# A change to a kernel

A Trainium2 kernel in raw Bass for eight cores. Each change is traced through the code before it is run; then its result is given, and at the end why.

## The reference

~~~python
import math
import jax, jax.numpy as jnp
from jax import lax
import numpy as np
D_MODEL = 1024
BATCH = 4
SEQ = 4096
DEPTH = 2
D_MIX = D_MODEL
N_MIXERS = 4
D_GROUP = D_MIX // N_MIXERS
HEADS_PER_MIXER = 4
HEAD_DIM = D_GROUP // HEADS_PER_MIXER
CHUNK = 128
CONF_KERNEL = 31
POOL_WINDOWS = (2, 4, 8, 16)
SHORT_KERNEL = 3
N_EXPERTS = 16
N_EXPERT_GROUPS = 4
EXPERTS_PER_GROUP = N_EXPERTS // N_EXPERT_GROUPS
TOP_K = 2
D_EXPERT = 512
D_IN_GMLP = 2 * D_GROUP
D_IN_CONF = 2 * D_GROUP
D_IN_POOL = D_GROUP
D_IN_SCONV = 3 * D_GROUP
D_IN = D_IN_GMLP + D_IN_CONF + D_IN_POOL + D_IN_SCONV
ALPHA = (2 * DEPTH) ** 0.25
BETA = (8 * DEPTH) ** -0.25
LN_EPS = 1e-5
RMS_EPS = 1e-6
kernel_name = "hybrid_gmlp_conformer_pool_shortconv_sharedrouter_moe"
def layer_norm(x, g, b):
    xf = x.astype(jnp.float32)
    mu = jnp.mean(xf, -1, keepdims=True)
    var = jnp.mean(jnp.square(xf - mu), -1, keepdims=True)
    y = (xf - mu) * lax.rsqrt(var + LN_EPS)
    return (y * g.astype(jnp.float32) + b.astype(jnp.float32)).astype(x.dtype)
def group_rms_norm(y, g):
    B_, S_, _ = y.shape
    yf = y.astype(jnp.float32).reshape(B_, S_, N_MIXERS, D_GROUP)
    yf = yf * lax.rsqrt(jnp.mean(jnp.square(yf), -1, keepdims=True) + RMS_EPS)
    return (yf.reshape(B_, S_, D_MIX) * g.astype(jnp.float32)).astype(y.dtype)
def causal_depthwise_conv(x, w):
    K, C = w.shape
    return lax.conv_general_dilated(
        x, w[:, None, :].astype(x.dtype), window_strides=(1,),
        padding=[(K - 1, 0)], dimension_numbers=('NWC', 'WIO', 'NWC'),
        feature_group_count=C)
def spatial_gating_mixer(z, ln_g, ln_b, w_s, b_s):
    u, v = jnp.split(z, 2, axis=-1)
    v = layer_norm(v, ln_g, ln_b)
    B_, S_, _ = v.shape
    v = v.reshape(B_, S_ // CHUNK, CHUNK, HEADS_PER_MIXER, HEAD_DIM)
    mask = jnp.tril(jnp.ones((CHUNK, CHUNK), dtype=bool))
    w = jnp.where(mask, w_s, 0).astype(v.dtype)
    s = jnp.einsum('hts,bnshd->bnthd', w, v) + b_s.T[:, :, None].astype(v.dtype)
    return u * s.reshape(B_, S_, D_GROUP)
def conformer_conv_mixer(z, dw_w, dw_b, ln_g, ln_b, pw):
    a, g = jnp.split(z, 2, axis=-1)
    h = a * jax.nn.sigmoid(g)
    h = causal_depthwise_conv(h, dw_w) + dw_b.astype(h.dtype)
    h = jax.nn.silu(layer_norm(h, ln_g, ln_b))
    return h @ pw
def multiscale_pool_mixer(z, w_grp, scale):
    B_, S_, _ = z.shape
    G = len(POOL_WINDOWS)
    zg = z.astype(jnp.float32).reshape(B_, S_, G, HEAD_DIM)
    csum = jnp.pad(jnp.cumsum(zg, axis=1), ((0, 0), (1, 0), (0, 0), (0, 0)))
    windows = jnp.array(POOL_WINDOWS, dtype=jnp.int32)
    t = jnp.arange(S_, dtype=jnp.int32)[:, None]
    lo_idx = jnp.maximum(t + 1 - windows, 0)
    window_sum = csum[:, 1:] - csum[:, lo_idx, jnp.arange(G)]
    count = jnp.minimum(t + 1, windows).astype(jnp.float32)
    pooled = (window_sum / count[None, :, :, None] - zg).astype(z.dtype)
    y = jnp.einsum('bsgd,gde->bsge', pooled, w_grp).reshape(B_, S_, D_GROUP)
    return y * scale
def short_gated_conv_mixer(z, conv_w):
    b_gate, c_gate, h = jnp.split(z, 3, axis=-1)
    return b_gate * causal_depthwise_conv(c_gate * h, conv_w)
def hybrid_mixer(x, w_in, gm_ln_g, gm_ln_b, gm_w_s, gm_b_s, cf_dw_w, cf_dw_b,
                 cf_ln_g, cf_ln_b, cf_pw, pool_w, pool_scale, sc_w, mix_norm_g, w_o):
    z = x @ w_in
    o1 = D_IN_GMLP
    o2 = o1 + D_IN_CONF
    o3 = o2 + D_IN_POOL
    z_a, z_b, z_c, z_d = z[..., :o1], z[..., o1:o2], z[..., o2:o3], z[..., o3:]
    y = jnp.concatenate([
        spatial_gating_mixer(z_a, gm_ln_g, gm_ln_b, gm_w_s, gm_b_s),
        conformer_conv_mixer(z_b, cf_dw_w, cf_dw_b, cf_ln_g, cf_ln_b, cf_pw),
        multiscale_pool_mixer(z_c, pool_w, pool_scale),
        short_gated_conv_mixer(z_d, sc_w),
    ], axis=-1)
    return group_rms_norm(y, mix_norm_g) @ w_o
def grouped_moe(x, router_w, router_b, w_gate, w_up, w_down):
    B_, S_, D = x.shape
    xt = x.reshape(-1, D)
    logits = (xt @ router_w).astype(jnp.float32)
    sel = logits + router_b.astype(jnp.float32)
    grp = sel.reshape(-1, N_EXPERT_GROUPS, EXPERTS_PER_GROUP)
    grp_score = lax.top_k(grp, TOP_K)[0].sum(-1)
    best = jnp.argmax(grp_score, axis=-1)
    in_group = (jnp.arange(N_EXPERTS) // EXPERTS_PER_GROUP)[None, :] == best[:, None]
    masked = jnp.where(in_group, sel, -jnp.inf)
    _, idx = lax.top_k(masked, TOP_K)
    gates = jax.nn.softmax(jnp.take_along_axis(logits, idx, axis=-1), axis=-1)
    dense_gates = (jax.nn.one_hot(idx, N_EXPERTS, dtype=jnp.float32) * gates[..., None]).sum(1)
    y = jnp.zeros(xt.shape, jnp.float32)
    for e in range(N_EXPERTS):
        h = jax.nn.silu(xt @ w_gate[e]) * (xt @ w_up[e])
        y = y + dense_gates[:, e:e + 1] * (h @ w_down[e]).astype(jnp.float32)
    return y.astype(x.dtype).reshape(B_, S_, D)
def setup_inputs(seed: int = 0) -> dict:
    key = jax.random.key(seed)
    ks = jax.random.split(key, 24)
    L = DEPTH
    def nrm(k, shape, scale):
        return jax.random.normal(k, shape, jnp.float32) * scale
    return {
        "x": nrm(ks[0], (BATCH, SEQ, D_MODEL), 1.0),
        "w_in": nrm(ks[1], (L, D_MODEL, D_IN), D_MODEL ** -0.5),
        "gm_ln_g": 1.0 + nrm(ks[2], (L, D_GROUP), 0.02),
        "gm_ln_b": nrm(ks[3], (L, D_GROUP), 0.02),
        "gm_w_s": nrm(ks[4], (L, HEADS_PER_MIXER, CHUNK, CHUNK), CHUNK ** -0.5),
        "gm_b_s": 1.0 + nrm(ks[5], (L, HEADS_PER_MIXER, CHUNK), 0.02),
        "cf_dw_w": nrm(ks[6], (L, CONF_KERNEL, D_GROUP), CONF_KERNEL ** -0.5),
        "cf_dw_b": nrm(ks[7], (L, D_GROUP), 0.02),
        "cf_ln_g": 1.0 + nrm(ks[8], (L, D_GROUP), 0.02),
        "cf_ln_b": nrm(ks[9], (L, D_GROUP), 0.02),
        "cf_pw": nrm(ks[10], (L, D_GROUP, D_GROUP), D_GROUP ** -0.5),
        "pool_w": nrm(ks[11], (L, len(POOL_WINDOWS), HEAD_DIM, HEAD_DIM), HEAD_DIM ** -0.5),
        "pool_scale": 1.0 + nrm(ks[12], (L, D_GROUP), 0.02),
        "sc_w": nrm(ks[13], (L, SHORT_KERNEL, D_GROUP), SHORT_KERNEL ** -0.5),
        "mix_norm_g": 1.0 + nrm(ks[14], (L, D_MIX), 0.02),
        "w_o": nrm(ks[15], (L, D_MIX, D_MODEL), BETA * D_MIX ** -0.5),
        "ln1_g": 1.0 + nrm(ks[16], (L, D_MODEL), 0.02),
        "ln1_b": nrm(ks[17], (L, D_MODEL), 0.02),
        "router_w": nrm(ks[18], (D_MODEL, N_EXPERTS), D_MODEL ** -0.5),
        "router_b": nrm(ks[19], (N_EXPERTS,), 0.01),
        "exp_w_gate": nrm(ks[20], (L, N_EXPERTS, D_MODEL, D_EXPERT), D_MODEL ** -0.5),
        "exp_w_up": nrm(ks[21], (L, N_EXPERTS, D_MODEL, D_EXPERT), D_MODEL ** -0.5),
        "exp_w_down": nrm(ks[22], (L, N_EXPERTS, D_EXPERT, D_MODEL), BETA * D_EXPERT ** -0.5),
        "ln2_g": 1.0 + nrm(ks[23], (L, D_MODEL), 0.02),
        "ln2_b": nrm(jax.random.fold_in(ks[23], 1), (L, D_MODEL), 0.02),
    }
def reference(x, w_in, gm_ln_g, gm_ln_b, gm_w_s, gm_b_s, cf_dw_w, cf_dw_b, cf_ln_g,
              cf_ln_b, cf_pw, pool_w, pool_scale, sc_w, mix_norm_g, w_o, ln1_g, ln1_b,
              router_w, router_b, exp_w_gate, exp_w_up, exp_w_down, ln2_g, ln2_b):
    for l in range(DEPTH):
        m = hybrid_mixer(x, w_in[l], gm_ln_g[l], gm_ln_b[l], gm_w_s[l], gm_b_s[l],
                         cf_dw_w[l], cf_dw_b[l], cf_ln_g[l], cf_ln_b[l], cf_pw[l],
                         pool_w[l], pool_scale[l], sc_w[l], mix_norm_g[l], w_o[l])
        x = layer_norm(ALPHA * x + m, ln1_g[l], ln1_b[l])
        f = grouped_moe(x, router_w, router_b, exp_w_gate[l], exp_w_up[l], exp_w_down[l])
        x = layer_norm(ALPHA * x + f, ln2_g[l], ln2_b[l])
    return x
~~~

## The kernel

This version passes the check below. Parts that the changes do not touch are left out, as marked.

~~~python
from contextlib import ExitStack
import numpy as np
import concourse.bass as bass
import concourse.mybir as mybir
from concourse.bass_utils import run_bass_kernel_spmd
F32 = mybir.dt.float32
BF16 = mybir.dt.bfloat16
I32 = mybir.dt.int32
U32 = mybir.dt.uint32
ALU = mybir.AluOpType
AF = mybir.ActivationFunctionType
AX = mybir.AxisListType
_DSZ = {F32: 4, BF16: 2, I32: 4, U32: 4}
L = 2
D = 1024
# ... lines 16 to 19 left out
T = TM + HALO
NT = T // 128
NE = 16
DE = 512
NB = 512
ALPHA = float((2 * L) ** 0.25)
LN_EPS = 1e-5
RMS_EPS = 1e-6
BLOCKS = [(0, 128), (128, 512), (640, 512), (1152, 512), (1664, 384), (2048, 128)]
XW = D + 4
# ... lines 30 to 45 left out
def _pair_positions():
    def place(want):
        want = list(want)
# ... lines 49 to 51 left out
        def perms(xs):
            if not xs:
                yield []
            for i in range(len(xs)):
                for rest in perms(xs[:i] + xs[i + 1:]):
                    yield [xs[i]] + rest
        for pos in perms(want):
            if all(even([pos[k] for k, pr in enumerate(PAIRS) if e in pr]) for e in range(4)):
                return pos
# ... lines 61 to 66 stand in the diff
        self.h = handle
        self.dtype = dtype
        self.whole = whole
        self.entries = {}
# ... lines 71 to 86 left out
class Tile:
    def __init__(self, pool):
        self.pool = pool
        self.seq = None
        self.first = None
        self.last = None
        self.slot = None
        self.left = 0
        self.hist = {}
    def __call__(self, f0=0, f1=None, p0=0, p1=None, fn=None, dt=None):
        pl = self.pool
        if f1 is None:
            f1 = pl.F
        if p1 is None:
            p1 = pl.P
        assert 0 <= f0 < f1 <= pl.F and 0 <= p0 < p1 <= pl.P, (pl.name, f0, f1, p0, p1)
        return Ref(self, p0, p1, f0, f1, fn)
class Ref:
    __slots__ = ("tile", "p0", "p1", "f0", "f1", "fn")
    def __init__(self, tile, p0, p1, f0, f1, fn):
# ... lines 107 to 111 left out
        self.fn = fn
    def v(self, fn):
        g = self.fn
        return Ref(self.tile, self.p0, self.p1, self.f0, self.f1, fn if g is None else (lambda ap: fn(g(ap))))
# ... lines 116 to 128 left out
    def ap(self):
        a = self.buf.h[self.p0:self.p1, self.f0:self.f1]
        return a if self.fn is None else self.fn(a)
def _ov(a, b):
    return a[0] < b[1] and b[0] < a[1] and a[2] < b[3] and b[2] < a[3]
def _cov(o, i):
# ... lines 135 to 141 stand in the diff
        self.e = eng
        self.ticket = 0
        self.seen = {}
LAT = 0.14
DMA_BW = 0.34e6
DMA_LAT = 2.0
class Prog:
    def __init__(self, nc, st):
# ... lines 150 to 156 left out
        self.engs = [self.pe, self.act, self.dve, self.pool, self.sp]
        self.ops = []
        self.sems = {}
        for E in self.engs:
# ... lines 161 to 164 left out
        for E, n in ((self.sp, 24), (self.pool, 24)):
            for k in range(n):
                key = "d_%s%d" % (E.name, k)
                self.sems[key] = st.enter_context(nc.semaphore(key))
# ... lines 169 to 173 left out
    def sbpool(self, name, n, F, dt=F32, P=128):
        p = Pool(name, P, F, dt)
        for k in range(n):
            h = self.st.enter_context(self.nc.sbuf_tensor("s_%s%d" % (name, k), [P, F], dt))
            p.slots.append(Buf(h, dt, False))
        p.free = [(0.0, k) for k in range(n)]
        return p
    def sb(self, name, F, dt=F32, P=128):
        return Tile(self.sbpool(name, 1, F, dt, P))
    def dram(self, name, parts):
        p = Pool(name, 1, parts, F32)
# ... lines 185 to 191 stand in the diff
        o.w = list(w)
        o.r = list(r)
        o.dur = dur
        o.idx = len(self.ops)
        o.prio = o.idx + self.prio_shift
# ... lines 197 to 202 stand in the diff
        o.end = 0.0
        self.ops.append(o)
# ... lines 205 to 211 stand in the diff
                    if (wr or x.tile.pool.whole) and _ov(box, b):
                        for q in p:
                            if wr or q.E is not o.E:
                                preds[q.idx] = q
            for x in o.w:
                b = x.box
                for (box, wr), p in x.tile.hist.items():
                    if _ov(box, b):
                        for q in p:
                            preds[q.idx] = q
            preds.pop(o.idx, None)
            o.npred = len(preds)
            for q in preds.values():
                q.succ.append(o)
# ... lines 226 to 231 left out
            for x in o.r:
                h = x.tile.hist
                k = (x.box, False)
                h.setdefault(k, []).append(o)
# ... lines 236 to 238 left out
            o.tiles = list(seen.values())
            for t in o.tiles:
                t.left += 1
                if t.seq is None:
                    t.seq = t.pool.n_tiles
                    t.pool.n_tiles += 1
                    t.first = o.idx
                t.last = o.idx
    def spares(self):
        pools = {}
        for o in self.ops:
            for t in o.tiles:
                pools.setdefault(id(t.pool), (t.pool, {}))[1][id(t)] = t
        for p, ts in pools.values():
            ev = []
            for t in ts.values():
                ev.append((t.first, 1))
                ev.append((t.last + 0.5, -1))
# ... lines 257 to 262 left out
            assert p.spare >= 0, (p.name, most, len(p.slots))
    def schedule(self):
        self.link()
        self.spares()
        ready = {E.name: [] for E in self.engs}
        for o in self.ops:
            if o.npred == 0:
                ready[o.E.name].append(o)
        efree = {E.name: 0.0 for E in self.engs}
        tab = None
        dma_free = 0.0
        order = []
        n = len(self.ops)
        while len(order) < n:
            best = None
            for E in self.engs:
                ef = efree[E.name]
                cand = None
                for o in ready[E.name]:
                    s = o.ready
                    ok = True
                    need = {}
# ... lines 285 to 314 left out
            for t in o.tiles:
                if t.slot is None:
# ... lines 317 to 322 left out
                    else:
                        p.next_seq += 1
                        while p.next_seq in p.given:
                            p.next_seq += 1
                            q = p.live.get(p.next_seq - 1)
                            if q is not None:
# ... lines 329 to 331 left out
            dur = o.dur
            if E is self.act and o.tab is not None:
                if tab is not None and o.tab != tab:
                    dur += 2.6
                tab = o.tab
            if o.kind == "d":
                efree[E.name] = s + dur
                st = max(s + dur, dma_free)
                dma_free = st + o.nbytes / DMA_BW
                end = dma_free + DMA_LAT
            else:
                end = s + dur
                efree[E.name] = end
                if o.kind == "r":
                    for e in o.engs:
                        efree[e.name] = max(efree[e.name], efree[e.name] + 0.15)
            o.end = end
            for t in o.tiles:
                t.left -= 1
                if end > (t.hist.get("end") or 0.0):
                    t.hist["end"] = end
                if t.left == 0:
                    p = t.pool
                    del p.live[t.seq]
                    if t.hist.get("early"):
                        p.early -= 1
                    p.free.append((t.hist["end"] + LAT, t.slot))
                    p.free.sort()
            for q in o.succ:
                lat = 0.0 if (q.E is E and o.kind == "c" and E is self.pe) else (0.06 if q.E is E else LAT)
                if end + lat > q.ready:
                    q.ready = end + lat
                q.npred -= 1
                if q.npred == 0:
                    ready[q.E.name].append(q)
            order.append(o)
        self.length = max(o.end for o in order)
        return order
    def stuck(self, ready):
        out = []
        for E in self.engs:
            for o in sorted(ready[E.name], key=lambda o: o.prio)[:2]:
                out.append((E.name, o.idx, [(t.pool.name, t.seq, t.pool.next_seq, len(t.pool.free)) for t in o.tiles
                                            if t.slot is None]))
        return out
    def region(self, fn, w, r, engs, dur=0.4, E=None):
        o = self.add(E or self.dve, fn, w, r, dur, "r")
        o.engs = engs
        return o
    def _wait(self, E, sk, val):
        if E.seen.get(sk, 0) >= val:
            return
        E.e.wait_ge(self.sems[sk], val)
        E.seen[sk] = val
    def emit(self, order):
        for o in order:
# ... lines 388 to 393 stand in the diff
                    if (wr or (x.buf.whole and (sk != E.name or o.kind == "r"))) and _ov(box, b) and need.get(sk, 0) < val:
                        need[sk] = val
            for x in o.w:
                b = x.box
                for (box, sk, wr), val in x.buf.entries.items():
                    if _ov(box, b):
                        if sk == E.name and E is self.pe and o.kind == "c":
                            continue
                        if need.get(sk, 0) < val:
                            need[sk] = val
            if dma:
# ... lines 405 to 407 left out
                if self.dcount[key]:
                    need[key] = max(need.get(key, 0), self.dcount[key])
            if o.kind == "r":
                def wait(engs=o.engs, need=need):
                    for e in engs:
                        for sk, val in need.items():
                            if e.seen.get(sk, 0) < val:
                                e.e.wait_ge(self.sems[sk], val)
                ins = o.fn(wait)
            else:
                for sk, val in need.items():
                    self._wait(E, sk, val)
                ins = o.fn(E.e)
            if dma:
                self.dcount[key] += 16
                ins.then_inc(self.sems[key], 16)
                sk, val = key, self.dcount[key]
            else:
# ... lines 426 to 431 stand in the diff
                if o.kind != "r":
                    for k in [k for k in ent if _cov(b, k[0])]:
                        del ent[k]
                ent[(b, sk, True)] = val
            for x in o.r:
                x.buf.entries[(x.box, sk, False)] = val
# ... lines 438 to 440 left out
def build(n_layers=L, stop=None):
    nc = bass.Bass("TRN2", target_bir_lowering=False)
    def din(name, shape):
        return nc.dram_tensor(name, list(shape), F32, kind="ExternalInput").ap()
    x_d = din("x", [T, D])
    cst_d = din("cst", [128, 352])
    hm_d = din("hm", [128, 2])
    rbb_d = din("rbb", [128, NE])
    pp_d = din("pp", [L, 128, NPP])
    bc3_d = din("bc3", [L, 128, 768])
    lnp_d = din("lnp", [L, 128, 4096])
    gmwT_d = din("gmwT", [L, 128, 512])
    pbd_d = din("pbd", [L, 256, 128])
    w_in_d = din("w_in", [L, D, 2048])
    w_o_d = din("w_o", [L, D, D])
    cf_pw_d = din("cf_pw", [L, 256, 256])
    rw_d = din("router_w", [D, NE])
    wg_d = din("exp_w_gate", [L, NE, D, DE])
    wu_d = din("exp_w_up", [L, NE, D, DE])
# ... lines 460 to 482 stand in the diff
        for k in range(8):
            h = st.enter_context(nc.psum_tensor("ps%d" % k, [128, 512], F32))
# ... lines 485 to 495 stand in the diff
        identb = pg.sb("identb", 128, BF16)
        uppb = pg.sb("uppb", 128, BF16)
        onesb = pg.sb("onesb", 128, BF16)
# ... lines 499 to 501 left out
        rwb = pg.sb("rwb", 8 * NE, BF16)
        ppb = pg.sbpool("ppb", 2, NPP)
        bc3p = pg.sbpool("bc3", 1, 768)
        pwbp = pg.sbpool("pwb", 1, 512, BF16)
        pbdp = pg.sbpool("pbd", 1, 256, BF16)
        wmp = pg.sbpool("wm", 1, 512, BF16)
        cntp = pg.sbpool("cnt", 2, NQ)
        gcntp = pg.sbpool("gcnt", 2, 4)
        spm = pg.sb("spm", NT)
        ovi = pg.sbpool("ovi", L, 4, I32)
        nspi = pg.sbpool("nspi", L, 1, I32)
        iota17 = pg.sb("iota17", NT)
        mark = st.enter_context(nc.sbuf_tensor("s_mark", [1, 60 * L], BF16))
# ... lines 515 to 544 left out
        def act(out, in_, func, bias=None, scale=None, n=None):
            kw = {}
            if bias is not None:
                kw["bias"] = bias
            if scale is not None:
# ... lines 550 to 553 left out
            pg.add(ACT, lambda e: e.activation(out=out.ap, in_=in_.ap, func=func,
                                               **{k: (a.ap if isinstance(a, Ref) else a) for k, a in kw.items()}),
                   [out], rr, d, tab=TABS.get(func))
        def val(s):
            return s.ap if isinstance(s, Ref) else s
        def dd(E, n, two):
            if E is POOL:
                return 0.15 + n * (0.0022 if two else 0.0013)
            return 0.13 + n * 0.0011
        def tt(E, out, a, b, op, n=None):
            pg.add(E, lambda e: e.tensor_tensor(out=out.ap, in0=a.ap, in1=b.ap, op=op), [out], [a, b],
                   dd(E, n or out.n, True))
        def ts(E, out, a, s1, op0, s2=None, op1=None, n=None):
            rr = [a] + [s for s in (s1, s2) if isinstance(s, Ref)]
            if op1 is None:
                fn = lambda e: e.tensor_scalar(out=out.ap, in0=a.ap, scalar1=val(s1), scalar2=None, op0=op0)
            else:
                fn = lambda e: e.tensor_scalar(out=out.ap, in0=a.ap, scalar1=val(s1), scalar2=val(s2), op0=op0, op1=op1)
            pg.add(E, fn, [out], rr, dd(E, n or out.n, False))
        def stt(out, a, s, b, op0, op1, n=None):
            rr = [a, b] + ([s] if isinstance(s, Ref) else [])
            pg.add(DVE, lambda e: e.scalar_tensor_tensor(out=out.ap, in0=a.ap, scalar=val(s), in1=b.ap, op0=op0, op1=op1),
                   [out], rr, dd(DVE, n or out.n, True) + 0.05)
        def cpy(E, out, in_, n=None):
            n = n or out.n
            if E is ACT:
                pg.add(E, lambda e: e.copy(out=out.ap, in_=in_.ap), [out], [in_], 0.2 + n * 0.00084)
            else:
# ... lines 582 to 589 stand in the diff
            pg.add(DVE, lambda e: e.bn_aggr(out=out.ap, in_=in_.ap), [out], [in_], 0.13)
        def rsum(out, in_, n):
            pg.add(DVE, lambda e: e.reduce_sum(out=out.ap, in_=in_.ap, axis=AX.X), [out], [in_], 0.07 + n * 0.00108)
        def rsq(out, in_, eps, scale=None):
            act(out, in_, AF.Ln, bias=eps, scale=scale)
            act(out, out, AF.Exp, scale=-0.5)
        dma(SP, cst(), cst_d, [cst()], [], 128 * 1408)
        for t, d_ in ((hm, hm_d), (rbb, rbb_d)):
            dma(SP, t(), d_, [t()], [], 8192)
        mset(DVE, ones(), 1.0)
        mset(DVE, onesb(), 1.0)
        mset(DVE, epsl(), LN_EPS)
        mset(DVE, epsr(), RMS_EPS)
# ... lines 603 to 614 stand in the diff
        inuse = [0]
        def newk():
            inuse[0] += 1
            return Tile(KP)
        def drop(n, most=11):
            inuse[0] -= n
            while stream and stream[0] is not None and inuse[0] < most:
                stream.pop(0)()
        def want_w_in(l, lw):
            lw.win = [None] * 4
            def piece(c):
# ... lines 626 to 631 stand in the diff
        def want_w_o(l, lw):
            lw.wo = [None] * 2
            def piece(c):
                t = newk()
                dma(POOL, t().v(lambda ap: ap.rearrange("p (k n) -> p k n", k=4)),
                    w_o_d[l, c * 512:(c + 1) * 512, :].rearrange("(k p) n -> p k n", p=128), [t()], lw.after, 128 * 4096 * 4)
# ... lines 638 to 654 stand in the diff
        def load_params(l, lw):
            lw.pp = Tile(ppb)
            lw.bc3 = Tile(bc3p)
            lw.pwb = Tile(pwbp)
            lw.pbd = Tile(pbdp)
            lw.wm = Tile(wmp)
            dma(SP, lw.pp(), pp_d[l], [lw.pp()], [], 128 * NPP * 4)
            dma(SP, lw.bc3(), bc3_d[l], [lw.bc3()], [], 128 * 768 * 4)
            wst = Tile(FP)
            dma(SP, wst(0, 512), gmwT_d[l], [wst(0, 512)], [], 128 * 2048)
            dma(POOL, lw.pwb().v(lambda ap: ap.rearrange("p (k n) -> p k n", k=2)),
                cf_pw_d[l].rearrange("(k p) n -> p k n", p=128), [lw.pwb()], [], 256 * 1024)
            dma(POOL, lw.pbd().v(lambda ap: ap.rearrange("p (k n) -> p k n", k=2)),
                pbd_d[l].rearrange("(k p) n -> p k n", p=128), [lw.pbd()], [], 256 * 512)
            tt(DVE, lw.wm().v(lambda ap: ap.rearrange("p (h t) -> p h t", h=4)),
               wst(0, 512).v(lambda ap: ap.rearrange("p (h t) -> p h t", h=4)),
               maskT.v(lambda ap: ap.rearrange("p (o t) -> p o t", o=1).to_broadcast([128, 4, 128])), ALU.mult, n=512)
# ... lines 672 to 680 stand in the diff
            for j in range(2):
                for k in range(31):
                    c = PP_DW + j * 31 + k
                    o = lw.dg[j](k * 128, (k + 1) * 128)
                    if k % 2:
                        ts(POOL, o, identb(), lw.pp(c, c + 1), ALU.mult, 0.0, ALU.add)
# ... lines 687 to 689 left out
        for a, c in zip(rsem, rsem[1:]):
            assert c.num == a.num + 1
        rswd = [st.enter_context(nc.semaphore("rw%d" % k)) for k in range(L)]
        osem = [[st.enter_context(nc.semaphore("og%d_%d" % (g, k))) for k in range(5)] for g in range(4 * L)]
        regs = [nc.alloc_registers("og%d" % k) for k in range(5)]
        ENGN = [E.name for E in pg.engs]
        def done(E=DVE):
            marks[0] += 1
            o = mark[0:1, marks[0] - 1:marks[0]]
            if E is ACT:
                return nc.scalar.copy(out=o, in_=onesb(0, 1, 0, 1).ap)
            return E.e.memset(o, 0.0)
        class Chain:
            def __init__(self, sems):
                self.sems = sems
                self.keys = [PE, ACT, DVE, "load", "store"]
# ... lines 706 to 708 left out
            def wait(self, E, k):
                if k >= 0 and self.seen.get((E.name, k), 0) < self.count[k]:
                    E.e.wait_ge(self.sems[k], self.count[k])
                    self.seen[(E.name, k)] = self.count[k]
            def do(self, E, fn, w, r, d=None):
                need = {}
                for lst, wr in ((r, False), (w, True)):
                    for t in lst:
                        for (k, kw), v in self.hist.setdefault(id(t), {}).items():
                            if (wr or kw or t.pool.whole) and not (E is PE and self.keys[k] is PE):
                                need[k] = max(need.get(k, 0), v)
                for k, v in need.items():
                    if self.seen.get((E.name, k), 0) < v:
# ... lines 722 to 725 left out
                ins = fn(E.e)
# ... lines 727 to 731 left out
        class Steps:
# ... lines 733 to 741 left out
            def wait(self, E, k, v):
                if self.seen.get((E.name, k), 0) < v:
                    E.e.wait_ge(self.sem(k), v)
                    self.seen[(E.name, k)] = v
            def do(self, E, fn, w, r, d=False):
                need = {}
# ... lines 748 to 771 left out
            def end(self, engs=None):
                engs = engs or pg.engs
# ... lines 774 to 776 left out
                nc.multi_engine_barrier([E.e.engine for E in engs], sems_to_clear=range(rsem[0].num, rsem[-1].num + 1))
        def spill_region(l, lw):
# ... lines 779 to 811 left out
            def tile_body(i):
                S = Steps()
                S.do(SP, lambda e: e.dma_start(out=x().ap, in_=xs_d[bass.ds(i + SPILL0, 128), :]), [x], [], True)
                gt, t1 = rt(0, 16), rt(16, 40)
# ... lines 816 to 867 left out
            def store_body(t):
# ... lines 869 to 876 left out
                for k, v in S.count.items():
                    S.wait(POOL, k, v)
                scatter_dma(l, x(0, D), rgi(16, 17))(POOL.e).then_inc(rswd[l], 16)
# ... lines 880 to 882 left out
            def expert_body(ex, gt):
                S = Steps()
                V = lambda fn, w_, r_: S.do(DVE, fn, w_, r_)
                def load(t, src_of):
                    for c in range(2):
                        sf_ = stg[c]
                        i_ = sf_().ap.bitcast(F32)
                        src, dst = src_of(c, i_)
# ... lines 891 to 921 left out
        def group_overflow(l, lw, g):
# ... lines 923 to 932 left out
            def load():
                xb, pt = Tile(BP), bank()
                def fn():
# ... lines 936 to 945 left out
            def up(e4, w):
# ... lines 947 to 949 left out
                def fn():
# ... lines 951 to 968 left out
                part(fn, [b0, b1, sg, hT] + ([go] if e4 == 0 else []), [wg(), wu(), to(), cst(), xo()], [PE, ACT, DVE], DVE)
            def down(e4, w):
# ... lines 971 to 973 left out
                def fn():
# ... lines 975 to 983 left out
                part(fn, [b0, b1, xo], [wd(), hT(), go()], [PE, DVE], DVE)
            def store():
                def fn():
# ... lines 987 to 996 left out
                    V(lambda e: e.tensor_tensor(out=go(24, 25).ap, in0=lw.gcn(g, g + 1).ap, in1=iota_p.ap, op=ALU.is_gt), [go], [])
                    V(lambda e: e.scalar_tensor_tensor(out=go(25, 26).ap, in0=xo(D + 2, D + 3).ap, scalar=-60000.0,
                                                       in1=go(24, 25).ap, op0=ALU.add, op1=ALU.mult), [go], [xo, go])
                    V(lambda e: e.tensor_scalar(out=go(25, 26).ap, in0=go(25, 26).ap,
                                                scalar1=60000.0 + (0 if l == L - 1 else HALO), scalar2=None, op0=ALU.add), [go], [go])
                    V(lambda e: e.tensor_copy(out=go(26, 27).ap.bitcast(I32), in_=go(25, 26).ap), [go], [go])
                    C.do(POOL, scatter_dma(l, xo(0, D), go(26, 27).v(lambda ap: ap.bitcast(I32))), [], [xo, go], "store")
                    C.wait(POOL, 4)
                w = [xo, go]
                def body(wait):
                    with nc.If_cmp(regs[g], 0, "IS_GT"):
                        wait()
                        fn()
                    return done(POOL)
                pg.region(body, [xo(), go(), (OUTD if l == L - 1 else SOD)(24 + g, 25 + g)],
                          [cst(), epsl(), lw.ln2(), lw.gcn(), ZD()], [DVE, ACT, POOL], 0.25, POOL)
            return load, up, down, store
        def load_counts(l, lw):
            gi = lw.gi
            engs = pg.engs
            def body(wait):
                wait()
                for g in range(4):
# ... lines 1020 to 1029 stand in the diff
        def make_xT(l, b, xs):
            t0, nb = BLOCKS[b]
            xT = newk()
            for r, x in enumerate(xs):
                xb = Tile(BP)
# ... lines 1035 to 1041 left out
        def win(lw, kc, c0, c1):
            t = lw.win[c0 // 512]
            c = c0 % 512
            return t(kc * 512 + c, kc * 512 + c + (c1 - c0))
        def zmm(lw, bk, xT, nb, col0):
            for kc in range(8):
                mm(bk(0, nb), win(lw, kc, col0, col0 + 128), xT(kc * nb, (kc + 1) * nb), kc == 0, kc == 7)
        def G_tile(lw, xT, nb, r, y):
            c0 = r * 128
            puv = bank()
            for kc in range(8):
                mm(puv(), xT(kc * nb + c0, kc * nb + c0 + 128), lw.win[0](kc * 512, (kc + 1) * 512), kc == 0, kc == 7)
# ... lines 1054 to 1061 left out
            vb = Tile(GB)
# ... lines 1063 to 1077 left out
            yb = Tile(GB)
# ... lines 1079 to 1084 left out
        def rms_group(lw, yf, nb, gcol, y, c0, sqscale=None):
            p = bank()
            for j in range(2):
                sq = Tile(FP)
                act(sq(0, nb), yf[j], AF.Square, scale=sqscale[j] if sqscale else None)
                mm(p(0, nb), ones(), sq(0, nb), j == 0, j == 1, f32=True)
            ve = Tile(FP)
# ... lines 1092 to 1260 left out
        def router(l, b, lg, xs, cnt_in, gc_in):
            nt = len(xs)
# ... lines 1263 to 1265 left out
            i0 = BLOCKS[b][0] // 128
# ... lines 1267 to 1303 left out
            cnt = Tile(cntp)
# ... lines 1305 to 1314 left out
            gb = ohb(n24, n24 + n4)
# ... lines 1316 to 1327 left out
            gcn = Tile(gcntp)
# ... lines 1329 to 1335 left out
            t1 = sc(12, 12 + nt)
# ... lines 1337 to 1381 left out
        def moe_layer(l, lw, more):
# ... lines 1383 to 1397 left out
            def expert(g, e4, tiles, w, between):
# ... lines 1399 to 1404 left out
                for fc in range(4):
# ... lines 1406 to 1418 left out
                    sg = Tile(FP)
# ... lines 1420 to 1449 left out
            lw.ln2 = load_lnp(l, 1)
# ... lines 1451 to 1453 left out
            for g in range(4):
# ... lines 1455 to 1458 left out
                for e4 in range(4):
                    w = lw.ex[g * 4 + e4]
                    assert None not in w
# ... lines 1462 to 1465 left out
                    drop(3)
# ... lines 1467 to 1478 left out
            drop(4)
            spill_region(l, lw)
            stream and stream.pop(0)
            drop(0, 7)
        def mixer_layer(l, lw):
            last = l == L - 1
# ... lines 1485 to 1490 stand in the diff
            mset(DVE, spm(), 0.0)
            for b, (t0, nb) in enumerate(BLOCKS):
                so = last and b == 0
# ... lines 1494 to 1528 stand in the diff
                st_.nb = nb
                if so:
                    continue
# ... lines 1532 to 1542 stand in the diff
            cpy(DVE, lw.gi(), gcn())
            s = Tile(SMP)
            rsum(s(0, 1), spm(), NT)
            p = bank()
# ... lines 1547 to 1551 left out
        dma(POOL, rwb(), rw_d.rearrange("(p k) n -> p (k n)", k=8), [rwb()], [], 128 * 512)
        lws = [W() for _ in range(L)]
        for l, lw in enumerate(lws):
            lw.after = []
            lw.ex = [None] * NE
            want_w_in(l, lw)
            stream.append(None)
            want_w_o(l, lw)
            stream.append(None)
            for e in range(NE):
                want_expert(l, lw, e)
        for l, lw in enumerate(lws):
            nx = lws[l + 1] if l + 1 < L else None
            mixer_layer(l, lw)
            def more(l=l, nx=nx):
                if nx is not None:
                    load_params(l + 1, nx)
            moe_layer(l, lw, more)
            if nx is not None:
                load_diag(nx)
                nx.ln1 = load_lnp(l + 1, 0)
                ts(POOL, nx.ln1(), nx.ln1(), ALPHA, ALU.mult, 0.0, ALU.add, n=2048)
# ... lines 1574 to 1602 left out
def kernel(x, w_in, gm_ln_g, gm_ln_b, gm_w_s, gm_b_s, cf_dw_w, cf_dw_b, cf_ln_g, cf_ln_b, cf_pw, pool_w,
# ... lines 1604 to 1607 left out
    pp = np.zeros((L, 128, NPP), np.float32)
# ... lines 1609 to 1664 left out
~~~

## The check

Each version is built for the chip and then run in the instruction-level simulator with its race detector on. The run must end, and the outputs must be finite and agree with the reference within bounds. A version can fail by a data race, a semaphore race, a deadlock, NaN or inf, wrong values, a read of memory that it has not written, or a refusal by the build. The simulator fills memory that was never written with NaN and refuses most reads of bytes that still belong to an earlier tile.

## Change 1, to the kernel above

~~~diff
--- before.py
+++ after.py
@@ -61,6 +61,7 @@
         return None
     return place((0, 2, 4, 5, 6, 10)), place((3, 7, 8, 9, 11, 13))
 POSA, POSB = _pair_positions()
+PRE = (4, 6, 8, 10, 11, 13, 14, 15)
 NPOS = 14
 class Buf:
     def __init__(self, handle, dtype, whole):
@@ -135,7 +136,7 @@
     return o[0] <= i[0] and i[1] <= o[1] and o[2] <= i[2] and i[3] <= o[3]
 class Op:
     __slots__ = ("E", "fn", "w", "r", "dur", "idx", "npred", "succ", "ready", "kind", "nbytes", "newt", "tiles", "tab",
-                 "end", "prio", "engs")
+                 "end", "prio", "engs", "deps", "sk", "val")
 class Eng:
     def __init__(self, name, eng):
         self.name = name
@@ -185,7 +186,7 @@
         p.slots.append(Buf(None, F32, False))
         p.free = [(0.0, 0)]
         return Tile(p)
-    def add(self, E, fn, w=(), r=(), dur=0.1, kind="c", nbytes=0, tab=None):
+    def add(self, E, fn, w=(), r=(), dur=0.1, kind="c", nbytes=0, tab=None, deps=()):
         o = Op()
         o.E = E
         o.fn = fn
@@ -197,6 +198,7 @@
         o.kind = kind
         o.nbytes = nbytes
         o.tab = tab
+        o.deps = list(deps)
         o.succ = []
         o.npred = 0
         o.ready = 0.0
@@ -205,7 +207,7 @@
         return o
     def link(self):
         for o in self.ops:
-            preds = {}
+            preds = {q.idx: q for q in o.deps}
             for x in o.r:
                 b = x.box
                 for (box, wr), p in x.tile.hist.items():
@@ -388,6 +390,9 @@
             E = o.E
             dma = o.kind == "d"
             need = {}
+            for q in o.deps:
+                if need.get(q.sk, 0) < q.val:
+                    need[q.sk] = q.val
             for x in o.r:
                 b = x.box
                 for (box, sk, wr), val in x.buf.entries.items():
@@ -426,6 +431,7 @@
                 E.ticket += 1
                 ins.then_inc(self.sems[E.name], 1)
                 sk, val = E.name, E.ticket
+            o.sk, o.val = sk, val
             for x in o.w:
                 ent = x.buf.entries
                 b = x.box
@@ -460,23 +466,24 @@
     wd_d = din("exp_w_down", [L, NE, DE, D])
     xs_d = nc.dram_tensor("xs_rows", [NROWS, XW], F32).ap()
     x1_d = nc.dram_tensor("x1_rows", [T, D], F32).ap()
+    bw_d = nc.dram_tensor("bw", [L, NE, 3, 128, 4096], BF16).ap()
     out_d = nc.dram_tensor("out", [TM, D], F32, kind="ExternalOutput").ap()
     with ExitStack() as st:
         pg = Prog(nc, st)
         PE, ACT, DVE, POOL, SP = pg.pe, pg.act, pg.dve, pg.pool, pg.sp
         KP = pg.sbpool("k", 11, 4096, BF16)
         XP = pg.sbpool("x", 9, XW)
-        FP = pg.sbpool("f", 11, 544)
+        FP = pg.sbpool("f", 15, 544)
         HP = pg.sbpool("h", 4, 544, BF16)
-        BP = pg.sbpool("b", 3, 1024, BF16)
+        BP = pg.sbpool("b", 2, 1024, BF16)
         TP = pg.sbpool("t", 1, 1024, BF16)
         XO = pg.sbpool("xo", 1, XW)
         GO = pg.sbpool("go", 1, 32)
         GP = pg.sbpool("g", 5, 256)
-        GB = pg.sbpool("gb", 4, 256, BF16)
+        GB = pg.sbpool("gb", 2, 256, BF16)
         SMP = pg.sbpool("sm", 12, 32)
         LP = pg.sbpool("lp", 1, 2048)
-        RP = pg.sbpool("r", 10, 96)
+        RP = pg.sbpool("r", 6, 96)
         RBP = pg.sbpool("rb", 2, 112, BF16)
         PSP = Pool("ps", 128, 512, F32, True)
         PSP.names = []
@@ -485,11 +492,12 @@
             PSP.slots.append(Buf(h, F32, True))
         PSP.free = [(0.0, k) for k in range(8)]
         IXP = pg.sbpool("ix", 2, 32, U32)
-        YP = pg.sbpool("y", 3, 2048, BF16)
+        YP = pg.sbpool("y", 2, 2048, BF16)
         OUTD = pg.dram("outd", 40)
         XSD = pg.dram("xsd", 32)
         SOD = pg.dram("sod", 40)
         ZD = pg.dram("zd", 32)
+        BWD = [pg.dram("bwd%d" % l, NE * 3) for l in range(L)]
         cst = pg.sb("cst", 352)
         hm = pg.sb("hm", 2)
         rbb = pg.sb("rbb", NE)
@@ -582,8 +590,8 @@
                 pg.add(E, lambda e: e.tensor_copy(out=out.ap, in_=in_.ap), [out], [in_], dd(E, n, False))
         def mset(E, out, v):
             pg.add(E, lambda e: e.memset(out.ap, v), [out], [], 0.1 + out.n * 0.001)
-        def dma(E, out, in_, w, r, nbytes):
-            pg.add(E, lambda e: e.dma_start(out=val(out), in_=val(in_)), w, r, 1.0 if E is POOL else 0.08, "d", nbytes)
+        def dma(E, out, in_, w, r, nbytes, deps=()):
+            pg.add(E, lambda e: e.dma_start(out=val(out), in_=val(in_)), w, r, 1.0 if E is POOL else 0.08, "d", nbytes, deps=deps)
         def bns(out, in_, n=None):
             pg.add(DVE, lambda e: e.bn_stats(out=out.ap, in_=in_.ap), [out], [in_], 0.1 + (n or in_.n) * 0.00115)
         def bna(out, in_):
@@ -603,12 +611,12 @@
         cpy(DVE, identb(), identf)
         tt(DVE, uppb(), maskT, identf, ALU.subtract)
         cpy(DVE, iota17(), cst(300, 300 + NT))
-        def zero_rows(after):
-            zt = Tile(XP)
-            mset(POOL, zt(), 0.0)
+        def zero_rows(deps):
+            zt = Tile(XO)
+            mset(DVE, zt(), 0.0)
             dma(SP, x1_d[0:HALO, :], zt(0, D), [ZD(31, 32)], [zt(0, D)], 128 * D * 4)
             for q in range(NQ + 5):
-                dma(SP, xs_d[q * 128:(q + 1) * 128, :], zt(), [ZD(q, q + 1)], [zt()] + after, 128 * XW * 4)
+                dma(SP, xs_d[q * 128:(q + 1) * 128, :], zt(), [ZD(q, q + 1)], [zt()], 128 * XW * 4, deps=deps)
         class W:
             pass
         stream = []
@@ -626,6 +634,7 @@
                 t = newk()
                 dma(POOL, t().v(lambda ap: ap.rearrange("p (k n) -> p k n", k=8)),
                     w_in_d[l, :, c * 512:(c + 1) * 512].rearrange("(p k) n -> p k n", k=8), [t()], [], 128 * 4096 * 4)
+                t.load = pg.ops[-1]
                 lw.win[c] = t
             for c in range(4):
                 stream.append(lambda c=c: piece(c))
@@ -638,17 +647,35 @@
                 lw.wo[c] = t
             for c in range(2):
                 stream.append(lambda c=c: piece(c))
+        def expert_src(l, e, k):
+            if k < 2:
+                return (lambda ap: ap.rearrange("p (c n) -> p c n", c=2),
+                        (wg_d, wu_d)[k][l, e].rearrange("(p c k) n -> p c (k n)", c=2, k=4))
+            return (lambda ap: ap.rearrange("p (k n) -> p k n", k=4),
+                    wd_d[l, e].rearrange("(k p) n -> p k n", p=128))
+        def copy_ahead(l, e, k):
+            deps = pg.ops[-1:]
+            if l == 0:
+                deps = deps + zeroed[-1:]
+            v, src = expert_src(l, e, k)
+            dma(POOL, v(bw_d[l, e, k]), src, [BWD[l](e * 3 + k, e * 3 + k + 1)], [], 128 * 4096 * 6, deps=deps)
+        zeroed = []
+        ahead = []
+        ticks = [0]
+        def tick(l):
+            ticks[0] += 1
+            if ahead and ticks[0] % 2 == 0:
+                copy_ahead(l, *ahead.pop(0))
         def want_expert(l, lw, e):
             lw.ex[e] = [None] * 3
             def piece(k):
                 t = newk()
-                if k < 2:
-                    o = t().v(lambda ap: ap.rearrange("p (c n) -> p c n", c=2))
-                    src = (wg_d, wu_d)[k][l, e].rearrange("(p c k) n -> p c (k n)", c=2, k=4)
+                if e in PRE:
+                    b_ = BWD[l](e * 3 + k, e * 3 + k + 1)
+                    dma(SP, t(), bw_d[l, e, k], [t()], [b_], 128 * 4096 * 2)
                 else:
-                    o = t().v(lambda ap: ap.rearrange("p (k n) -> p k n", k=4))
-                    src = wd_d[l, e].rearrange("(k p) n -> p k n", p=128)
-                dma(POOL, o, src, [t()], lw.after, 128 * 4096 * 4)
+                    v, src = expert_src(l, e, k)
+                    dma(POOL, t().v(v), src, [t()], lw.after, 128 * 4096 * 4)
                 lw.ex[e][k] = t
             for k in range(3):
                 stream.append(lambda k=k: piece(k))
@@ -672,9 +699,9 @@
             for j in range(2):
                 tt(DVE, lw.pp(PP_PG + j, PP_PG + j + 1), lw.pp(PP_PSC + j, PP_PSC + j + 1),
                    lw.pp(PP_MG + 2 + j, PP_MG + 3 + j), ALU.mult)
-        def load_lnp(l, which):
+        def load_lnp(l, which, after=()):
             t = Tile(LP)
-            dma(SP, t(), lnp_d[l, :, which * 2048:(which + 1) * 2048], [t()], [], 128 * 8192)
+            dma(SP, t(), lnp_d[l, :, which * 2048:(which + 1) * 2048], [t()], list(after), 128 * 8192)
             return t
         def load_diag(lw):
             lw.dg = [newk(), newk()]
@@ -1020,10 +1047,10 @@
                     nc.regs_load(regs[g], gi(g, g + 1, 0, 1).ap)
                 return done()
             pg.region(body, [], [gi()], engs)
-        def load_x(l, i):
+        def load_x(l, i, deps):
             x = Tile(XP)
             if l == 0:
-                dma(SP, x(0, D), x_d[i * 128:(i + 1) * 128, :], [x(0, D)], [], 128 * 4096)
+                dma(SP, x(0, D), x_d[i * 128:(i + 1) * 128, :], [x(0, D)], [], 128 * 4096, deps=deps)
             else:
                 dma(SP, x(0, D), x1_d[i * 128:(i + 1) * 128, :], [x(0, D)], [SOD(), ZD()], 128 * 4096)
             return x
@@ -1485,6 +1512,7 @@
             st_ = State()
             st_.h = st_.z = st_.c = None
             st_.nb = 0
+            ahead.extend((e, k) for e in PRE for k in range(3))
             cnt, gcn = Tile(cntp), Tile(gcntp)
             mset(DVE, cnt(), 0.0)
             mset(DVE, gcn(), 0.0)
@@ -1494,35 +1522,51 @@
                 end = b == len(BLOCKS) - 1
                 nt = nb // 128
                 i0 = t0 // 128
-                xs = [load_x(l, i0 + r) for r in range(nt)]
+                xs = ahead_x if b else [load_x(l, i0, [])]
+                if b == 0 and l == 0:
+                    drop(0, 4)
                 xT = make_xT(l, b, xs)
                 if b == 0:
                     if l == 0:
                         load_params(0, lw)
-                        drop(0, 5)
                         lw.after = [lw.win[3]()]
                         load_diag(lw)
                         stream.pop(0)
                         drop(0, 9)
-                        lw.ln1 = load_lnp(0, 0)
+                        lw.ln1 = load_lnp(0, 0, lw.after)
                         ts(POOL, lw.ln1(), lw.ln1(), ALPHA, ALU.mult, 0.0, ALU.add, n=2048)
-                        zero_rows(lw.after)
                         lw.after = []
                     stream.pop(0)
                 if b:
                     drop(0, 10)
+                if not end:
+                    t1, n1 = BLOCKS[b + 1]
+                    deps = [lw.win[1].load] if l == 0 and b == 0 else pg.ops[-1:]
+                    ahead_x = [load_x(l, t1 // 128 + r, deps) for r in range(n1 // 128)]
+                    if l == 0 and b == 1:
+                        zero_rows(pg.ops[-1:])
+                        zeroed.append(pg.ops[-1])
+                        cnt, gcn = router(0, 0, *held, cnt, gcn)
                 ys = None
                 if not so:
                     ys = [Tile(YP), Tile(YP)]
                     for r in range(nt):
                         G_tile(lw, xT, nb, r, ys[0])
+                        if b:
+                            tick(l)
                 if end:
                     drop(1, 10)
                 C_section(lw, xT, nb, st_, None if so else YV(ys[0], 2 * nb), so)
+                if b:
+                    tick(l)
                 if end:
                     drop(3, 10)
                 P_section(lw, xT, nb, st_, ys and ys[1], t0 == HALO, so)
+                if b:
+                    tick(l)
                 S_section(lw, xT, nb, st_, ys and ys[1], so)
+                if b:
+                    tick(l)
                 drop(1, 9 if end else 10)
                 if end:
                     drop(2, 9)
@@ -1532,11 +1576,16 @@
                 lg = Tile(RP)
                 for r in range(nt):
                     O_tile(lw, nb, r, ys, xs[r])
+                    if b:
+                        tick(l)
                 if end:
                     drop(2, 7)
                 for r in range(nt):
                     A_tile(lw, xs[r], lg, r)
-                cnt, gcn = router(l, b, lg, xs, cnt, gcn)
+                if l == 0 and b == 0:
+                    held = lg, xs
+                else:
+                    cnt, gcn = router(l, b, lg, xs, cnt, gcn)
             ts(DVE, valid(), cnt(), iota_p, ALU.is_gt)
             lw.gcn = gcn
             lw.gi = Tile(ovi)
~~~

### Trace

1. The diff, hunk by hunk.
- `PRE` is added: 8 expert numbers.
- `Op` gains `deps`, `sk`, `val`. `add` takes `deps`, `link` seeds `preds` from it, `emit` waits on `q.sk`/`q.val` and records `o.sk, o.val`.
- `bw_d` is a new internal DRAM tensor [L, 16, 3, 128, 4096] in bf16.
- Pools: FP 11→15, BP 3→2, GB 4→2, RP 10→6, YP 3→2. `BWD` adds one DRAM tracking tile per layer, 48 parts each.
- `dma` takes `deps`. `zero_rows` uses an XO tile and a DVE memset.
- `want_w_in` stores `t.load`.
- `expert_src`, `copy_ahead`, `zeroed`, `ahead`, `ticks` and `tick` are new. `want_expert` reads `bw_d` by SP for experts in `PRE`.
- `load_lnp` takes `after`, and `load_x` takes `deps`.
- `mixer_layer`: `ahead.extend`, x loads one block early, `zero_rows` and block 0's router moved into block 1, `tick(l)` calls added.

2. Space, in bytes per partition. FP gains 4·544·4 = 8704. BP loses 2048, GB loses 2·512 = 1024, RP loses 4·384 = 1536, YP loses 4096. The losses sum to 8704, so the net change is 0 and SBUF is as full as before.

3. Can a dep wait on something not yet recorded? `copy_ahead` uses `pg.ops[-1:]`, `zero_rows(pg.ops[-1:])` uses the op just added, and `lw.win[1].load` is an op from the preceding `drop(0, 4)`. All are earlier ops. `link` makes them predecessors, so `emit` meets them first and `o.sk, o.val = sk, val` is set. For a DMA key, `need[key] = max(need.get(key, 0), self.dcount[key])` makes each reuse wait for the previous DMA on that semaphore. The Trainium skill warns about two in-flight DMAs sharing one semaphore; that line excludes it.

4. Stream order in layer 0, block 0. `inuse` starts at 0, and `drop(0, 4)` pops the four w_in pieces. `make_xT` makes 5, then `load_diag` takes two, making 7. `stream.pop(0)` removes the `None`, and `drop(0, 9)` pops two w_o pieces. `lw.win[3]` and `lw.win[1].load` both exist before use.

5. XP has 9 slots. At block 1 the held x of block 0 (1), block 1's xs (4) and the ahead loads of block 2 (4) make 9. The held router is then traced and frees one later. At block 2, 4 + 4 = 8. The zero tile has moved to XO, so the peak fits exactly.

6. YP has two slots and each block that is not `so` creates two tiles, so a later block's tiles wait for the earlier block's readers. The RP, GB and BP peaks also depend on left-out lines and cannot be formed; no printed line shows an excess.

7. Is `xs_d` still zeroed before block 0's rows are scattered? `zero_rows` is traced in block 1 before `router(0, 0, *held, cnt, gcn)`, and each zero DMA writes its own `ZD(q, q + 1)`. The router's scatter operands are left out, but the program order remains zero first, scatter second.

8. New DMAs. The source of `copy_ahead` is fp32 and its destination bf16, a cast, issued on POOL. The Trainium skill's DMA page ties casting to the GpSimd software path, so this is legal. Shapes: for k < 2 both sides are [128, 2, 2048]; for k = 2 both are [128, 4, 1024]. The later SP load is bf16 to bf16 without a cast. A written part is ordered with its reader through the `BWD[l](e * 3 + k, e * 3 + k + 1)` boxes.

9. Who writes every part of `bw_d` that is read? Readers: `if e in PRE:` for all k in 0..2, so 8·3 = 24 parts per layer. The only writer is `copy_ahead`, called only from `tick`, under `if ahead and ticks[0] % 2 == 0`. `ahead.extend((e, k) for e in PRE for k in range(3))` queues 24 entries, the last being (15, 2).

10. Ticks in layer 0. Calls are guarded by `if b:`, so block 0 gives none. Per block there are nt after `G_tile`, one each after C, P and S, and nt after `O_tile`: 2·nt + 3.
- b = 1, 2, 3 (nb 512, nt 4): 11 each, totals 11, 22, 33.
- b = 4 (nb 384, nt 3): 9, total 42.
- b = 5 (nb 128, nt 1): 5, total 47.

`so` needs b == 0, so no counted block is skipped.

11. First trips: tick 1 does nothing, tick 2 copies (4, 0), tick 4 copies (4, 1). At the end of b = 3, 33 ticks have given 16 copies. The last even count is 46, the 23rd copy, which is (15, 1). Tick 47 is odd. Layer 0 ends with (15, 2) still in `ahead`.

12. Does anything flush it in layer 0? `tick` is called only in `mixer_layer`, and no diff line drains `ahead` in `moe_layer` or at the end of the mixer. Layer 1 extends the list to 25 and continues with ticks 48..94, which hold 24 even values. Its first pop, at tick 48, is `copy_ahead(1, 15, 2)`, with l = 1, so it writes `bw_d[1, 15, 2]`. Layer 1 is therefore complete: (15, 2) first, then 23 others. `bw_d[0, 15, 2]` has no writer anywhere.

13. Is it read? `want_expert(l, lw, e)` is queued for every e in both layers, and `assert None not in w` requires each expert's three pieces. Expert 15 of layer 0 issues `dma(SP, t(), bw_d[l, e, k], [t()], [b_], ...)` with k = 2. `link` finds no write for `BWD[0](47, 48)`, so nothing is waited for and the build does not object. The DMA brings 128 × 4096 never-written bf16 values into a K tile, which is expert 15's down projection.

14. Weighing. The missing copy follows from counts alone: 24 entries against 47 // 2 = 23 copies, on every schedule. The unwritten DRAM is NaN-filled, so NaN would follow in the down matmul, but the read of never-written bytes comes first. The tight pools whose users are left out are only possible faults. The forecast is a failure at the load of `bw_d[0, 15, 2]`, as a read of unwritten memory, with NaN as its consequence.

Verdict before the run: it reads memory that it has not written, or goes out of bounds (chance of passing: 4 in 100).

### Result

The version produced NaN or inf.

~~~text
NonfiniteError: bw has 524288 nan elements, 100%
~~~

## Trying a fix

Steps 11 to 13 found it: the 524288 NaN elements of `bw` are 128 × 4096, exactly the part `bw_d[0, 15, 2]`, whose copy stays in `ahead`. The repair drains `ahead` before each layer's mixer ends, because shifting the parity of `ticks[0]` would leave layer 1 with 23 copies.

~~~diff
--- before.py
+++ after.py
@@ -1587,4 +1587,6 @@
                 else:
                     cnt, gcn = router(l, b, lg, xs, cnt, gcn)
+            while ahead:
+                copy_ahead(l, *ahead.pop(0))
             ts(DVE, valid(), cnt(), iota_p, ALU.is_gt)
             lw.gcn = gcn
~~~

Layer 0 now issues 23 + 1 copies. Layer 1 starts with 24 entries and has 24 even ticks in 48 to 94, so its drain is empty. The added copy takes no SBUF slot, depends only on earlier ops and is traced before expert 15's loads. The remaining risk is a fault in layer 1, which the stop may have hidden: tile order, a race or a tight pool. The build passed, so slots are unlikely. Chance of passing: 88 in 100.

The patched version passed the check.

The run confirms that a drained `ahead` lets both layers pass in the simulator; the patched version was not run on a chip. The patch cures the fault. It gives up only the spreading of layer 0's last copy, which now follows the last block's router. The message does not name the part: its element count fits any part of `bw_d`, and the tick count picks `bw_d[0, 15, 2]`.

## Why change 1 failed

The deciding rule comes from the code, that each part of `bw_d` that is read needs a copy before it, and from the check's NaN fill. `link` orders a read only after writes that it finds, so a missing copy gives no wait and no refusal by the build. Before the change, every expert piece was loaded straight from the inputs, which needed no copy. A chip would be harmed (not run): by the code, that expert's down weights would be whatever the DRAM held.

The trace in hindsight. The real cause was reached. Steps 9 to 11 decided it, and step 12's recount also holds. Step 2's net change of 0 bytes recounts: 8704 gained and 2048 + 1024 + 1536 + 4096 lost.

Step 14 is right that the load reads unwritten memory, but it and the verdict name the wrong form of failure: the check did not refuse the read as unwritten, and NaN was not first met in the down matmul. The message is a NonfiniteError on `bw` itself.

Steps 5, 6 and 7 rested partly on left-out lines. The patched version keeps those pools and that zeroing order and passes, so in the simulator those doubts are settled.

To carry over. When copies are queued and issued from counted calls, count the copies that those calls issue in each layer, starting from the counter's value at the start of that layer, against the entries queued. Check that every part that is read has its copy before the read, and that no leftover is picked up under another layer's index.
